# A change to a kernel

A Trainium2 kernel in Tile for eight cores. Each change is traced through the code before it is run; then its result is given, and at the end why.

## The inputs

From the reference program:

~~~python
D_MODEL = 1024
BATCH = 1
SEQ = 1024
DEPTH = 1
GRID_W = 64
WIN_R = 8
WIN_C = 16
NA_HEADS = 8
NA_HEAD_DIM = D_MODEL // 16
NA_WIDTH = NA_HEADS * NA_HEAD_DIM
GLA_HEADS = 4
GLA_DK = D_MODEL // 16
GLA_DV = D_MODEL // 8
GLA_KEY_WIDTH = GLA_HEADS * GLA_DK
GLA_VAL_WIDTH = GLA_HEADS * GLA_DV
GLA_RANK = 16
GLA_TAU = 16.0
HGRN_HEADS = 4
HGRN_DK = 128
HGRN_DV = D_MODEL // 8
HGRN_KEY_WIDTH = HGRN_HEADS * HGRN_DK
HGRN_VAL_WIDTH = HGRN_HEADS * HGRN_DV
CHUNK = 16
N_BRANCHES = 3
PROJ_SIZES = (NA_WIDTH, NA_WIDTH, NA_WIDTH,
              GLA_KEY_WIDTH, GLA_KEY_WIDTH, GLA_VAL_WIDTH, GLA_VAL_WIDTH, 2 * GLA_RANK,
              HGRN_KEY_WIDTH, 2 * HGRN_KEY_WIDTH, HGRN_VAL_WIDTH, HGRN_VAL_WIDTH,
              N_BRANCHES * D_MODEL)
PROJ_WIDTH = sum(PROJ_SIZES)
FFN_HIDDEN = ((8 * D_MODEL // 3 + 255) // 256) * 256
N_MOD = 6
RMS_EPS = 1e-6
NEG_INF = -1e30
F_FLOOR = 1e-30
kernel_name = 'hybrid_na_gla_hgrn2_encoder'
_drawn_inputs = setup_float32
def setup_float32(seed: int = 0) -> dict:
    key = jax.random.key(0)
    ks = jax.random.split(key, 24)
    nrm = lambda k, shape, scale: jax.random.normal(k, shape, jnp.float32) * scale
    return {
        'x': nrm(ks[0], (BATCH, SEQ, D_MODEL), 1.0),
        'c': nrm(ks[1], (BATCH, D_MODEL), 1.0),
        'w_ada': nrm(ks[2], (DEPTH, D_MODEL, N_MOD * D_MODEL), D_MODEL ** -0.5),
        'b_ada': nrm(ks[3], (DEPTH, N_MOD * D_MODEL), 0.02),
        'norm1_w': 1.0 + nrm(ks[4], (DEPTH, D_MODEL), 0.02),
        'w_in': nrm(ks[5], (DEPTH, D_MODEL, PROJ_WIDTH), D_MODEL ** -0.5),
        'na_rpb': nrm(ks[6], (DEPTH, NA_HEADS, 2 * WIN_R - 1, 2 * WIN_C - 1), 0.1),
        'gla_lr_up': nrm(ks[7], (DEPTH, 2, GLA_RANK, GLA_KEY_WIDTH), GLA_RANK ** -0.5),
        'gla_lr_bias': nrm(ks[8], (DEPTH, 2, GLA_KEY_WIDTH), 0.02),
        'gla_norm_w': 1.0 + nrm(ks[9], (DEPTH, GLA_DV), 0.02),
        'hgrn_lb_logits': nrm(ks[10], (DEPTH, 2 * HGRN_KEY_WIDTH), 1.0),
        'hgrn_norm_w': 1.0 + nrm(ks[11], (DEPTH, HGRN_DV), 0.02),
        'w_proj_na': nrm(ks[12], (DEPTH, NA_WIDTH, D_MODEL), NA_WIDTH ** -0.5),
        'w_proj_gla': nrm(ks[13], (DEPTH, GLA_VAL_WIDTH, D_MODEL), GLA_VAL_WIDTH ** -0.5),
        'w_proj_hgrn': nrm(ks[14], (DEPTH, HGRN_VAL_WIDTH, D_MODEL), HGRN_VAL_WIDTH ** -0.5),
        'w_out': nrm(ks[15], (DEPTH, D_MODEL, D_MODEL), D_MODEL ** -0.5),
        'norm2_w': 1.0 + nrm(ks[16], (DEPTH, D_MODEL), 0.02),
        'w_ffn_gate': nrm(ks[17], (DEPTH, D_MODEL, FFN_HIDDEN), D_MODEL ** -0.5),
        'w_ffn_up': nrm(ks[18], (DEPTH, D_MODEL, FFN_HIDDEN), D_MODEL ** -0.5),
        'w_ffn_down': nrm(ks[19], (DEPTH, FFN_HIDDEN, D_MODEL), FFN_HIDDEN ** -0.5),
        'final_norm_w': 1.0 + nrm(ks[20], (D_MODEL,), 0.02),
    }
def setup_float32(seed=0):
    import zlib
    import numpy as np
    out = dict(_drawn_inputs(seed))
    spreads = {}
    factors = {'norm1_w': 4.489,
     'na_rpb': 79.175,
     'gla_lr_bias': 22.076,
     'gla_norm_w': 25.45,
     'hgrn_norm_w': 26.31,
     'norm2_w': 17.354,
     'final_norm_w': 24.605}
    for name, (base, spread) in spreads.items():
        noise = np.random.default_rng([zlib.crc32(name.encode()), seed]).standard_normal(out[name].shape)
        drawn = base * np.exp(spread * noise) if base else spread * noise
        out[name] = __import__('jax').numpy.asarray(drawn.astype(out[name].dtype))
    for name, factor in factors.items():
        out[name] = (out[name] * factor).astype(out[name].dtype)
    return out
def setup_inputs():
    return {k: jnp.asarray(v).astype(jnp.bfloat16) for k, v in setup_float32(0).items()}
~~~

## The kernel

This version passes the check below. Parts that the changes do not touch are left out, as marked.

~~~python
import numpy as np
import ml_dtypes
import concourse.bass as bass
from concourse import mybir
from concourse.kernels.custom_comms.mesh import (
    tile_mesh_allgather_device,
    tile_mesh_alltoall_device,
)
BF = mybir.dt.bfloat16
F32 = mybir.dt.float32
U8 = mybir.dt.uint8
AF = mybir.ActivationFunctionType
OP = mybir.AluOpType
AX = mybir.AxisListType
CORES = ("core_a", "core_b", "hbm")
ALL = [list(range(8))]
D = 1024
FH = 2816
def input_shard_spec():
    return {
        "na_rpb": (None, CORES, None, None),
    }
def _consts():
# ... lines 24 to 29 left out
        for base, n, d0 in ((0, 896, -3), (896, 640, -2)):
# ... lines 31 to 40 left out
    rev = eye[::-1]
# ... lines 42 to 52 left out
    b = ml_dtypes.bfloat16
    return (
        dm.astype(b),
        np.concatenate([eye, rev, f64], 1).astype(b),
        perm.astype(b),
        lm.reshape(128, 192),
        eye,
    )
def kernel(tc, ins, outs):
    nc = tc.nc
    V, S, G, T, SP = nc.vector, nc.scalar, nc.gpsimd, nc.tensor, nc.sync
# ... lines 64 to 70 left out
    mod_g = nc.dram_tensor("mod_g", [4096], F32)
    rp_d = nc.dram_tensor("rp_d", [640], BF)
    pid = nc.partition_id()
    rev = pid // 4
    h4 = pid % 4
    w_in = ins["w_in"][0]
    wv = w_in.rearrange("(k p) n -> p k n", p=128)
    from contextlib import ExitStack
    es = ExitStack()
    with es:
        cst = es.enter_context(tc.sbuf_pool(name="cst", bufs=1))
        pp = es.enter_context(tc.psum_pool(name="pp", bufs=1))
        def bank(dt=F32, n=512):
            return pp.tile([128, n], dt, tag="a", bufs=4, name="ps_a")
        def bank2():
            return pp.tile([128, 640], F32, tag="s2", bufs=2, name="ps_s2")
        NB = 14
        wpool = es.enter_context(tc.sbuf_pool(name="wst", bufs=NB))
        cnt = {"alloc": 0, "rel": 0}
        def slot_tile():
            assert cnt["alloc"] - NB < cnt["rel"], "slot still in use"
            cnt["alloc"] += 1
            return wpool.tile([128, 4096], BF, tag="w", name="w")
        half = cst.tile([128, 16], F32, name="half")
        G.memset(half[:], -0.5)
        dmy = cst.tile([128, 1], F32, name="dmy")
        G.memset(dmy[:], 1.0)
        early = es.enter_context(ExitStack())
        ep = early.enter_context(tc.sbuf_pool(name="early", bufs=1))
        wa = slot_tile()[:, 0:2048].rearrange("p (k n) -> p k n", k=8)
        xr = [slot_tile()[:].rearrange("p (t n) -> p t n", t=4) for _ in range(2)]
        xT = [slot_tile()[:].rearrange("p (k n) -> p k n", k=8) for _ in range(2)]
        wfA = slot_tile()[:].rearrange("p (k n) -> p k n", k=8)
        wfB = slot_tile()[:, 0 : 8 * 336].rearrange("p (k n) -> p k n", k=8)
        wa2 = slot_tile()[:].rearrange("p (k n) -> p k n", k=8)
        wav = ins["w_ada"][0].rearrange("(k p) n -> p k n", p=128)
        man = tc.manual_schedule()
        man.__enter__()
        c8 = ep.tile([8, 128], BF, name="c8")
        SP.dma_start(out=c8[:], in_=ins["c"][0].rearrange("(k p) -> k p", p=128))
        for i in range(2):
            (S if i else SP).dma_start(
                out=wa[:, 4 * i : 4 * i + 4, :], in_=wav[:, 4 * i : 4 * i + 4, bass.ds(pid * 256, 256)]
            )
        idj = cst.tile([128, 384], BF, name="idj")
        G.dma_start(out=idj[:], in_=ij_d[:, :])
        I, J, F64 = idj[:, 0:128], idj[:, 128:256], idj[:, 256:384]
        ba = ep.tile([1, 256], BF, name="ba")
        G.dma_start(out=ba[:], in_=ins["b_ada"][:, bass.ds(pid * 256, 256)])
        eye8 = cst.tile([8, 8], F32, name="eye8")
        G.dma_start(out=eye8[:], in_=eye_d[0:8, 0:8])
        pm = cst.tile([128, 128], BF, name="pm")
        G.dma_start(out=pm[:], in_=perm_d[bass.ds(rev, 1), :, :].rearrange("o p n -> p (o n)"))
        nst = cst.tile([16, 128], BF, name="nst")
        G.dma_start(out=nst[0:8, :], in_=ins["norm1_w"][0].rearrange("(k p) -> k p", p=128))
        G.dma_start(out=nst[8:16, :], in_=ins["norm2_w"][0].rearrange("(k p) -> k p", p=128))
        rp = ep.tile([1, 2, 640], BF, name="rp")
        V.memset(rp[:], 0.0)
        G.dma_start(out=rp[:, 0, 64:529], in_=ins["na_rpb"][0].rearrange("o a b -> o (a b)"))
        lmk = cst.tile([128, 192], U8, name="lmk")
        G.dma_start(out=lmk[:], in_=lm_d[:, :])
        lru = cst.tile([16, 64], BF, name="lru")
# ... lines 133 to 138 left out
        lrb16 = cst.tile([128, 1], BF, name="lrb16")
# ... lines 140 to 147 left out
        G.tensor_tensor(out=dmy[:], in0=dmy[:], in1=half[:, 0:1], op=OP.pow)
        x = ins["x"][0]
        def load_x(t):
            row = rev * (7 - 2 * t) + t
            return SP.dma_start(out=xr[t // 4][:, t % 4, :], in_=x[bass.ds(row * 128, 128), :])
        for t in range(6):
            load_x(t)
        th = ep.tile([8, 128], F32, name="th")
        ca8 = ep.tile([8, 128], BF, name="ca8")
        S.activation(out=th[:], in_=c8[:], func=AF.Sigmoid)
        V.tensor_tensor(out=ca8[:], in0=th[:], in1=c8[:], op=OP.mult)
        psb = bank(BF, 1024)
        T.transpose(out=psb[:, 0:8], in_=ca8[:], identity=idj[0:8, 0:8])
        ca = cst.tile([128, 8], BF, name="ca")
        V.tensor_copy(out=ca[:], in_=psb[:, 0:8])
        ml = ep.tile([1, 256], F32, name="ml")
# ... lines 164 to 166 left out
        cnt["rel"] = 1
        gate = V.tensor_tensor(out=ml[:], in0=ps0[0:1, 0:256], in1=ba[:], op=OP.add)
        mrow = ep.tile([8, 256], F32, name="mrow")
        tile_mesh_allgather_device(tc, mrow[:], ml[:], "R p f -> S (R p) f", replica_groups=ALL)
        def after(inst, dep):
            tc.add_manual_dep(
                inst.ins, dep.ins.name,
                mybir.DependencyInfo(mybir.DependencyClass.Sync, mybir.DependencyReason.DATA),
                reason="bulk loads stay behind the modulation exchange",
            )
        after(load_x(6), gate)
        load_x(7)
        segs = [
            (wfA, 0, 3616 + pid * 128, 128),
            (wfA, 128, 3104 + h4 * 128, 128),
            (wfB, 320, 3072 + rev * 16, 16),
            (wfB, 192, 4640 + h4 * 128, 128),
            (wfB, 64, 2048 + h4 * 128, 128),
            (wfB, 0, 1024 + pid * 64, 64),
            (wfA, 256, 1536 + h4 * 64, 64),
            (wfA, 320, 1792 + h4 * 64, 64),
            (wfA, 384, pid * 64, 64),
            (wfA, 448, 512 + pid * 64, 64),
        ]
        xo = cst.tile([128, D], BF, name="xo")
        for i, (tl, dst, src, n) in enumerate(segs):
            SP.dma_start(out=tl[:, :, dst : dst + n], in_=wv[:, :, bass.ds(src, n)])
            if i == 5:
                SP.dma_start(out=xo[:], in_=x[bass.ds(pid * 128, 128), :])
        ssq = ep.tile([128, 16], F32, name="ssq")
        rst = ep.tile([128, 16], F32, name="rst")
        def rstd(dst, src, n, eps=1e-6):
            G.tensor_scalar(out=src, in0=src, scalar1=1.0 / n, scalar2=eps, op0=OP.mult, op1=OP.add)
            G.tensor_tensor(out=dst, in0=src, in1=half[:, 0 : src.shape[1]], op=OP.pow)
        junk = ep.tile([128, D], BF, name="junk")
        junk2 = ep.tile([128, D], BF, name="junk2")
        def sumsq(eng, src, col):
            if eng is S:
                S.activation(out=junk[:], in_=src, func=AF.Square, accum_out=ssq[:, col : col + 1])
            else:
                V.scalar_tensor_tensor(
                    out=junk2[:], in0=src, scalar=1.0, in1=src, op0=OP.mult, op1=OP.mult,
                    accum_out=ssq[:, col : col + 1],
                )
        xoT = ep.tile([128, 8, 128], BF, name="xoT")
        def trans(src, col, dst, pmat):
            dg = ep.tile([128, 128], BF, name="dg", bufs=4)
            V.tensor_scalar_mul(out=dg[:], in0=pmat, scalar1=rst[:, col : col + 1])
            for g in range(2):
                ps = bank()
                for kk in range(4):
                    k = g * 4 + kk
                    T.matmul(
                        ps[:, kk * 128 : kk * 128 + 128],
                        lhsT=src[:, k * 128 : k * 128 + 128], rhs=dg[:], start=True, stop=True,
                    )
                o = dst(g)
                i = ps[:].rearrange("p (k n) -> p k n", k=4)
                if g == 0 or col % 2:
                    S.copy(out=o, in_=i)
                else:
                    V.tensor_copy(out=o, in_=i)
        def xsrc(t):
            return xo[:] if t == 8 else xr[t // 4][:, t % 4, :]
        def stats(*grp):
            for t in grp:
                sumsq(S if t % 2 else V, xsrc(t), t)
            rstd(rst[:, grp[0] : grp[-1] + 1], ssq[:, grp[0] : grp[-1] + 1], D)
        def xtrans(t):
            trans(xsrc(t), t, lambda g: xT[t // 4][:, g * 4 : g * 4 + 4, (t % 4) * 128 : (t % 4) * 128 + 128], pm[:])
        hT = xT
        def modulate(hf):
            for k in range(8):
                V.tensor_scalar(out=hT[hf][:, k, :], in0=xT[hf][:, k, :], scalar1=A1[:, k : k + 1],
                                scalar2=ab[:, k : k + 1], op0=OP.mult, op1=OP.add)
        stats(0, 1)
        stats(2, 3)
        rfl = rp[:, 0, 64:529]
        rfa = rfl.ap
        V.tensor_copy(
            out=rp[:, 1, 64:529],
            in_=bass.AP(rfl.tensor, rfl.offset + 464, [list(rfa[0]), [-1, 465]]),
        )
        SP.dma_start(out=rp_d[:].rearrange("(o n) -> o n", o=1),
                    in_=rp[:, bass.ds(rev, 1), :].rearrange("p o n -> p (o n)"))
        bia = cst.tile([128, 1536], BF, name="bia")
        braw = cst.tile([128, 896], BF, name="braw")
        msk = cst.tile([128, 1536], BF, name="msk")
        base = rp_d[:]
        for q in range(2):
            SP.dma_start(
                out=braw[q * 64 : q * 64 + 64, :],
                in_=bass.AP(
                    base.tensor,
                    base.offset + (64 + 15 - 63 + (1 - q) * 31),
                    [[1, 64], [31, 14], [1, 64]],
                ),
            )
        SP.dma_start(out=msk[:], in_=dm_d[bass.ds(rev, 1), :, :].rearrange("o p n -> p (o n)"))
        SP.dma_start(out=wa2[:], in_=wav[:, :, bass.ds(2048 + pid * 512, 512)])
        xtrans(0)
        xtrans(1)
        stats(4, 5)
        xtrans(2)
        xtrans(3)
        ab = cst.tile([128, 48], F32, name="ab")
        nwc = cst.tile([128, 16], F32, name="nwc")
        A1 = cst.tile([128, 8], F32, name="A1")
        A2 = cst.tile([128, 8], F32, name="A2")
        psb = bank(BF, 1024)
        T.transpose(out=psb[:, 0:8], in_=nst[0:8, :], identity=idj[0:8, 0:8])
        V.tensor_copy(out=nwc[:, 0:8], in_=psb[:, 0:8])
        ps = bank()
        for j in range(2):
            T.transpose(out=ps[:, j * 8 : j * 8 + 8], in_=mrow[:, j * 128 : j * 128 + 128], identity=eye8[:])
        V.tensor_copy(out=ab[:, 0:16].rearrange("p (r j) -> p j r", j=2),
                      in_=ps[:, 0:16].rearrange("p (j r) -> p j r", j=2))
        V.scalar_tensor_tensor(out=A1[:], in0=ab[:, 8:16], scalar=1.0, in1=nwc[:, 0:8], op0=OP.add, op1=OP.mult)
        modulate(0)
        stats(6, 7)
        xtrans(4)
        xtrans(5)
        xtrans(6)
        xtrans(7)
        modulate(1)
        cnt["rel"] = 3
        stats(8)
        trans(xo[:], 8, lambda g: xoT[:, g * 4 : g * 4 + 4, :], I)
        hoT = cst.tile([128, 8, 128], BF, name="hoT")
        for k in range(8):
            G.tensor_scalar(out=hoT[:, k, :], in0=xoT[:, k, :], scalar1=A1[:, k : k + 1],
                            scalar2=ab[:, k : k + 1], op0=OP.mult, op1=OP.add)
        gv = ins["w_ffn_gate"][0].rearrange("(k p) n -> p k n", p=128)
        uv = ins["w_ffn_up"][0].rearrange("(k p) n -> p k n", p=128)
        dv = ins["w_ffn_down"][0].rearrange("(k p) n -> p k n", p=128)
        wov = ins["w_out"][0].rearrange("(k p) n -> p k n", p=128)
        specs = []
        for c0 in [2560, 5152] + [5664 + 512 * j for j in range(6)]:
            specs.append((wv[:, :, c0 : c0 + 512], 8, 512))
        for n in ("w_proj_na", "w_proj_gla", "w_proj_hgrn"):
            specs.append((ins[n][0].rearrange("(k p) n -> p k n", p=128), 4, D))
        for i in range(2):
            specs.append((wov[:, 4 * i : 4 * i + 4, :], 4, D))
        for j0 in range(0, 22, 4):
            nj = min(4, 22 - j0)
            for vw in (gv, uv):
                specs.append((vw[:, :, j0 * 128 : (j0 + nj) * 128], 8, nj * 128))
        for j0 in range(0, 22, 4):
            nj = min(4, 22 - j0)
            specs.append((dv[:, j0 : j0 + nj, :], nj, D))
        wts = []
        def pump():
            while len(wts) < len(specs) and cnt["alloc"] - NB < cnt["rel"]:
                src, k, n = specs[len(wts)]
                t = slot_tile()[:, 0 : k * n].rearrange("p (k n) -> p k n", k=k)
                SP.dma_start(out=t, in_=src)
                wts.append(t)
        def release(n=1):
            cnt["rel"] += n
            pump()
        pump()
        early.close()
        lin = es.enter_context(ExitStack())
        lp = lin.enter_context(tc.sbuf_pool(name="lin", bufs=1, reuse_waits="tile"))
        W = (1024, 512)
        qr = [lp.tile([128, W[b]], BF, name=f"qr{b}") for b in range(2)]
        qP = [lp.tile([128, W[b]], BF, name=f"qP{b}") for b in range(2)]
        kS = [lp.tile([128, 1024], BF, name=f"kS{b}") for b in range(2)]
        Tl = [{1 << n: lp.tile([128, W[b] >> n], F32, name=f"T{b}_{n}") for n in range(8)} for b in range(2)]
        S32 = [lp.tile([128, 256], BF, name=f"S32{b}") for b in range(2)]
        PT = [lp.tile([128, 8, 128], BF, name=f"PT{b}") for b in range(2)]
        vt = lp.tile([128, 8, 336], BF, name="vt")
# ... lines 339 to 343 left out
        send = cst.tile([128, 8, 320], BF, name="send")
        qz = lp.tile([128, D], BF, name="qz")
        kq = lp.tile([128, D], BF, name="kq")
        G.memset(qz[0:64, :], 0.0)
        nwb = cst.tile([128, 256], BF, name="nwb")
        G.dma_start(out=nwb[:, 0:128], in_=ins["gla_norm_w"][0:1, :].partition_broadcast(128))
        G.dma_start(out=nwb[:, 128:256], in_=ins["hgrn_norm_w"][0:1, :].partition_broadcast(128))
        lrb = cst.tile([128, 1], F32, name="lrb")
        nwh = cst.tile([128, 256], F32, name="nwh")
        def proj(c0, hf):
            ps = bank()
            for k in range(8):
                T.matmul(ps[:], lhsT=wfA[:, k, c0 : c0 + 128], rhs=hT[hf][:, k, :], start=k == 0, stop=k == 7)
            return ps
        ml2 = lp.tile([1, 512], F32, name="ml2")
        ba2 = lp.tile([1, 512], BF, name="ba2")
        G.dma_start(out=ba2[:], in_=ins["b_ada"][:, bass.ds(2048 + pid * 512, 512)])
        mrow2 = lp.tile([8, 512], F32, name="mrow2")
        a = Tl[0][1]
        for hf in range(2):
            sl = slice(hf * 512, hf * 512 + 512)
            ps = proj(0, hf)
            sg = lp.tile([128, 512], F32, tag="sg", name="sg", bufs=2)
            S.activation(out=sg[:], in_=ps[:], func=AF.Sigmoid)
            V.tensor_scalar_max(out=a[:, sl], in0=sg[:], scalar1=1e-30)
            S.activation(out=kS[0][:, sl], in_=ps[:], func=AF.Sigmoid, scale=-1.0)
        for hf in range(2):
            sl = slice(hf * 512, hf * 512 + 512)
            ps = proj(128, hf)
            sg = lp.tile([128, 512], F32, tag="sg", name="sg", bufs=2)
            S.activation(out=sg[:], in_=ps[:], func=AF.Sigmoid)
            V.tensor_tensor(out=qr[0][:, sl], in0=ps[:], in1=sg[:], op=OP.mult)
            V.tensor_tensor(out=qP[0][:, sl], in0=qr[0][:, sl], in1=a[:, sl], op=OP.mult)
        def vproj(c):
            ps = bank()
            for k in range(8):
                T.matmul(ps[:, 0:336], lhsT=hT[c // 4][:, k, (c % 4) * 128 : (c % 4) * 128 + 128],
                         rhs=wfB[:, k, :], start=k == 0, stop=k == 7)
            S.copy(out=vt[:, c, :], in_=ps[:, 0:336])
        def kc(br, c):
            return kS[br][:, c * 128 : c * 128 + 128]
        def qc(src, br, c):
            b0 = c * 128 if br == 0 else (c % 4) * 128
            return src[br][:, b0 : b0 + 128]
        def small(level, src, br):
            ps = bank()
            for c in range(8):
                kk, qq = kc(br, c), qc(src, br, c)
                o = c * 32
                for b in range(4):
                    T.matmul(ps[32 * b : 32 * b + 32, o : o + 32],
                             lhsT=kk[:, 32 * b : 32 * b + 32], rhs=qq[:, 32 * b : 32 * b + 32],
                             start=True, stop=True, tile_position=(0, 32 * b))
            V.copy_predicated(
                out=S32[br][:].rearrange("p (n i) -> p n i", i=32),
# ... lines 399 to 401 left out
        def update(h, br):
            nb = W[br] // (2 * h)
            tl = Tl[br][h]
            tv = tl[:].rearrange("p (n t) -> p n t", t=2)
            qv = qP[br][:].rearrange("p (n t h) -> p n t h", t=2, h=h)[:, :, 1, :]
            V.tensor_tensor(out=qv, in0=qv, in1=tv[:, :, 0:1].to_broadcast([128, nb, h]), op=OP.mult)
            for o in range(1024 // W[br]):
                kv = kS[br][:, o * W[br] : (o + 1) * W[br]].rearrange("p (n t h) -> p n t h", t=2, h=h)[:, :, 0, :]
                V.tensor_tensor(out=kv, in0=kv, in1=tv[:, :, 1:2].to_broadcast([128, nb, h]), op=OP.mult)
            G.tensor_tensor(out=Tl[br][2 * h][:], in0=tv[:, :, 0], in1=tv[:, :, 1], op=OP.mult)
        def lin_levels(br):
            small(0, qr, br)
            yield
            small(1, qP, br)
            yield
            for n in range(4):
                update(1 << n, br)
                small(n + 2, qP, br)
                yield
            update(16, br)
            for b in range(4):
                G.tensor_copy(out=PT[br][32 * b : 32 * b + 32, :, 32 * b : 32 * b + 32],
                              in_=S32[br][32 * b : 32 * b + 32, :].rearrange("p (c i) -> p c i", c=8))
            ps = bank()
            for c in range(8):
                kk, qq = kc(br, c), qc(qP, br, c)
                o = c * 32
                for b in (0, 64):
                    T.matmul(ps[b : b + 32, o : o + 32], lhsT=kk[:, b : b + 32],
                             rhs=qq[:, b + 32 : b + 64], start=True, stop=True, tile_position=(0, b))
            for b in (0, 64):
                S.copy(out=PT[br][b : b + 32, :, b + 32 : b + 64],
                       in_=ps[b : b + 32, 0:256].rearrange("p (c i) -> p c i", c=8))
            yield
            update(32, br)
            ps = bank()
            for c in range(8):
                kk, qq = kc(br, c), qc(qP, br, c)
                T.matmul(ps[0:64, c * 64 : c * 64 + 64], lhsT=kk[:, 0:64], rhs=qq[:, 64:128],
                         start=True, stop=True)
            S.copy(out=PT[br][0:64, :, 64:128], in_=ps[0:64, :].rearrange("p (c i) -> p c i", c=8))
            yield
            update(64, br)
        KT = [lp.tile([128, 8, 128], BF, name=f"KT{b}") for b in range(2)]
        Sb = [lp.tile([128, 8, 128], BF, name=f"Sb{b}") for b in range(2)]
        st = [[lp.tile([128, 128], F32, name=f"st{br}{i}") for i in range(2)] for br in range(2)]
        vs = [slice(192, 320), slice(64, 192)]
        so = [192, 64]
        def lin_out(br):
# ... lines 451 to 455 left out
            for c0, c1 in ((0, 4), (4, 7)):
                ps = bank()
                for c in range(c0, c1):
                    T.matmul(ps[:, (c - c0) * 128 : (c - c0 + 1) * 128], lhsT=KT[br][:, c, :],
                             rhs=vt[:, c, vs[br]], start=True, stop=True)
                for c in range(c0, c1):
                    p = ps[:, (c - c0) * 128 : (c - c0 + 1) * 128]
                    cur, nxt = st[br][c % 2], st[br][(c + 1) % 2]
                    tcol = c if br == 0 else c % 4
                    if c == 0:
                        V.tensor_copy(out=nxt[:], in_=p)
                    else:
                        V.scalar_tensor_tensor(out=nxt[:], in0=cur[:], scalar=Tl[br][128][:, tcol : tcol + 1],
                                               in1=p, op0=OP.mult, op1=OP.add)
                    if br == 1 and c == 3:
                        V.tensor_copy(out=nxt[64:128, :], in_=nxt[0:64, :])
                        V.memset(nxt[0:64, :], 0.0)
                    S.copy(out=Sb[br][:, c + 1, :], in_=nxt[:])
            yield
            for c in range(8):
                ps = bank()
                T.matmul(ps[:, 0:128], lhsT=PT[br][:, c, :], rhs=vt[:, c, vs[br]], start=True, stop=c == 0)
                if c:
                    T.matmul(ps[:, 0:128], lhsT=qc(qP, br, c), rhs=Sb[br][:, c, :], start=False, stop=True)
                slot = rev * (7 - 2 * c) + c
                S.copy(out=send[:, bass.ds(slot, 1), so[br] : so[br] + 128],
                       in_=ps[:, 0:128].unsqueeze(1))
                if c % 4 == 3:
                    yield
        lrT = lp.tile([16, D], BF, name="lrT")
        def gla_qk(hf):
            ps = proj(256, hf)
            o = slice(hf * 64, hf * 64 + 64)
            S.mul(out=qr[1][o, :], in_=ps[0:64, :], mul=0.125)
            V.tensor_copy(out=kS[1][o, hf * 512 : 512 + hf * 512], in_=ps[64:128, :])
        def gla_decay():
            V.tensor_copy(out=lrb[:], in_=lrb16[:])
            psb = bank(BF, 1024)
            for c in range(8):
                T.transpose(out=psb[0:16, c * 128 : c * 128 + 128], in_=vt[:, c, 320:336], identity=I)
            V.tensor_copy(out=lrT[:], in_=psb[0:16, :])
            zp = bank()
            for hf in range(2):
                T.matmul(zp[hf * 64 : hf * 64 + 64, :], lhsT=lru[:],
                         rhs=lrT[:, hf * 512 : hf * 512 + 512], start=True, stop=True)
            za = lp.tile([128, 512], F32, tag="sg", bufs=2, name="za")
            zb = lp.tile([128, 512], F32, tag="sg", bufs=2, name="zb")
            S.activation(out=za[:], in_=zp[:], func=AF.Abs, bias=lrb[:])
            V.tensor_scalar(out=zb[:], in0=zp[:], scalar1=lrb[:], scalar2=0.0, op0=OP.add, op1=OP.min)
            S.activation(out=za[:], in_=za[:], func=AF.Exp, scale=-1.0)
            S.activation(out=za[:], in_=za[:], func=AF.Ln, bias=1.0)
            V.tensor_tensor(out=zb[:], in0=zb[:], in1=za[:], op=OP.subtract)
            S.activation(out=Tl[1][1][:], in_=zb[:], func=AF.Exp, scale=1.0 / 16)
            V.tensor_tensor(out=qP[1][:], in0=qr[1][:], in1=Tl[1][1][:], op=OP.mult)
        def na_qk(hf):
            sl = slice(hf * 512, hf * 512 + 512)
            ps = proj(384, hf)
            S.mul(out=qz[64:128, sl], in_=ps[0:64, :], mul=0.125)
            V.tensor_copy(out=kq[:, sl], in_=ps[:])
        nm = lp.tile([128, 8], F32, name="nm")
        sm = lp.tile([128, 8], F32, name="sm")
        ri = lp.tile([128, 8], F32, name="ri")
        def na_win(t):
            if t < 2:
                return 0, 4, (3 - t) * 128
            if t > 5:
                return 4, 4, (7 - t) * 128
            return t - 2, 5, 896
        naP = {}
        def na_a(t):
# ... lines 526 to 535 left out
            P = lp.tile([128, 640], BF, name="P", bufs=2)
# ... lines 537 to 539 left out
        def na_b(t):
            lo, nk, b0 = na_win(t)
            w = nk * 128
            P = naP[t]
            V.reciprocal(out=ri[:, t : t + 1], in_=sm[:, t : t + 1])
            psb = bank(BF, 1024)
            for j in range(nk):
                T.transpose(out=psb[:, j * 128 : j * 128 + 128], in_=P[:, j * 128 : j * 128 + 128], identity=I)
            Pt = lp.tile([128, 640], BF, name="Pt", bufs=2)
            V.tensor_copy(out=Pt[:, 0:w], in_=psb[:, 0:w])
            naP[t] = Pt
        def na_c(t):
            lo, nk, b0 = na_win(t)
            Pt = naP[t]
            po = bank()
            for j in range(nk):
                T.matmul(po[:, 0:64], lhsT=Pt[:, j * 128 : j * 128 + 128], rhs=vt[:, lo + j, 0:64],
                         start=j == 0, stop=j == nk - 1)
            slot = rev * (7 - 2 * t) + t
            S.mul(out=send[:, bass.ds(slot, 1), 0:64], in_=po[:, 0:64].unsqueeze(1), mul=ri[:, t : t + 1])
        Gt = cst.tile([128, D], BF, name="Gt")
        gt = cst.tile([128, 3072], BF, name="gt")
        def gates(i):
            w = wts[i]
            ps = bank()
            for k in range(8):
                T.matmul(ps[:], lhsT=hoT[:, k, :], rhs=w[:, k, :], start=k == 0, stop=k == 7)
            release()
            if i < 2:
                t1 = cst.tile([128, 512], F32, name="t1")
                S.activation(out=t1[:], in_=ps[:], func=AF.Tanh, scale=0.5)
                V.scalar_tensor_tensor(out=t1[:], in0=t1[:], scalar=1.0, in1=ps[:], op0=OP.add, op1=OP.mult)
                G.tensor_tensor(
                    out=Gt[:, i * 512 : i * 512 + 512].rearrange("p (h n) -> p h n", h=4),
                    in0=t1[:].rearrange("p (h n) -> p h n", h=4),
                    in1=nwh[:, i * 128 : i * 128 + 128].unsqueeze(1).to_broadcast([128, 4, 128]),
                    op=OP.mult,
                )
            else:
                S.activation(out=gt[:, (i - 2) * 512 : (i - 1) * 512], in_=ps[:], func=AF.Tanh, scale=0.5)
        H = lin_levels(0)
        for c in range(8):
            vproj(c)
            next(H)
        gla_qk(0)
        gla_qk(1)
        next(H, None)
        ps0 = bank()
        for k in range(8):
            T.matmul(ps0[0:1, :], lhsT=ca[:, k : k + 1], rhs=wa2[:, k, :], start=k == 0, stop=k == 7)
        V.tensor_tensor(out=ml2[:], in0=ps0[0:1, :], in1=ba2[:], op=OP.add)
        tile_mesh_allgather_device(tc, mrow2[:], ml2[:], "R p f -> S (R p) f", replica_groups=ALL)
        gla_decay()
        V.tensor_tensor(out=bia[:, 0:896], in0=braw[:], in1=msk[:, 0:896], op=OP.min)
        V.tensor_tensor(out=bia[:, 896:1536], in0=braw[:, 128:768], in1=msk[:, 896:1536], op=OP.min)
        V.tensor_scalar_mul(out=nwh[:], in0=nwb[:], scalar1=0.5)
        na_qk(0)
        na_qk(1)
        release(5)
        HO = lin_out(0)
        GL = lin_levels(1)
        next(HO)
        next(GL)
        next(HO)
        next(GL)
        na_a(0)
        next(HO)
        next(GL)
        na_a(1)
        na_b(0)
        next(HO)
        next(GL)
        na_c(0)
        t = 1
        for _ in range(4):
            na_a(t + 1)
            na_b(t)
            next(GL)
            na_c(t)
            t += 1
        next(GL, None)
        psb = bank(BF, 1024)
        T.transpose(out=psb[:, 0:16], in_=nst[:], identity=idj[0:16, 0:16])
        V.tensor_copy(out=nwc[:, 8:16], in_=psb[:, 8:16])
        ps = bank()
        for j in range(4):
            T.transpose(out=ps[:, j * 8 : j * 8 + 8], in_=mrow2[:, j * 128 : j * 128 + 128], identity=eye8[:])
        V.tensor_copy(out=ab[:, 16:48].rearrange("p (r j) -> p j r", j=4),
                      in_=ps[:, 0:32].rearrange("p (j r) -> p j r", j=4))
        V.scalar_tensor_tensor(out=A2[:], in0=ab[:, 32:40], scalar=1.0, in1=nwc[:, 8:16], op0=OP.add, op1=OP.mult)
        G.dma_start(out=mod_g[:].rearrange("(r f) -> r f", r=8), in_=mrow2[:])
        GO = lin_out(1)
        for i in range(4):
            if t < 7:
                na_a(t + 1)
            na_b(t)
            next(GO, None)
            if t >= 6:
                gates(t - 6)
            na_c(t)
            t += 1
            if t > 7:
                break
        for _ in GO:
            pass
        lin.close()
        wk = es.enter_context(tc.sbuf_pool(name="wk", bufs=1, reuse_waits="tile"))
        recv = wk.tile([128, 8, 320], BF, name="recv")
        tile_mesh_alltoall_device(tc, recv[:], send[:], replica_groups=ALL)
        g1b = wk.tile([128, D], F32, name="g1b")
        G.dma_start(out=g1b[:], in_=mod_g[0:1024].rearrange("(o n) -> o n", o=1).partition_broadcast(128))
        g2b = wk.tile([128, D], F32, name="g2b")
        G.dma_start(out=g2b[:], in_=mod_g[3072:4096].rearrange("(o n) -> o n", o=1).partition_broadcast(128))
        fnw = wk.tile([128, D], BF, name="fnw")
# ... lines 654 to 660 left out
        yT = wk.tile([128, 3, 4, 128], BF, name="yT")
        rna = wk.tile([128, 8, 64], BF, name="rna")
        V.tensor_copy(out=rna[:], in_=recv[:, :, 0:64])
        pscs = []
        for br, o in ((0, 64), (1, 192)):
            ps = bank()
            T.matmul(ps[:], lhsT=I, rhs=recv[:, 0:4, o : o + 128], start=True, stop=False)
            T.matmul(ps[:], lhsT=J, rhs=recv[:, 4:8, o : o + 128], start=False, stop=True)
            pscs.append(ps)
        psn = bank()
        for f in range(4):
            T.matmul(psn[:, f * 128 : f * 128 + 128], lhsT=rna[:, 2 * f : 2 * f + 2, :].rearrange("p a b -> p (a b)"),
                     rhs=I if f < 2 else J, start=True, stop=True)
        ss = wk.tile([128, 8], F32, name="ss")
        rs = wk.tile([128, 8], F32, name="rs")
        y = wk.tile([128, D], BF, name="y")
        for br in range(2):
            sq = wk.tile([128, 512], F32, name="sq", bufs=2)
            S.activation(out=sq[:], in_=pscs[br][:], func=AF.Square)
            V.tensor_reduce(out=ss[:, br * 4 : br * 4 + 4], in_=sq[:].rearrange("p (h n) -> p h n", h=4),
                            axis=AX.X, op=OP.add)
            rstd(rs[:, br * 4 : br * 4 + 4], ss[:, br * 4 : br * 4 + 4], 128)
        S.copy(out=yT[:, 0, :, :], in_=psn[:].rearrange("p (k n) -> p k n", k=4))
        mb = {}
        def wproj(b, n):
            sl = slice(n * 512, n * 512 + 512)
            ps = bank()
            for k in range(4):
                T.matmul(ps[:], lhsT=yT[:, b, k, :], rhs=wp[b][:, k, sl], start=k == 0, stop=k == 3)
            m = wk.tile([128, 512], BF, name=f"m{b}{n}")
            V.scalar_tensor_tensor(out=m[:], in0=gt[:, b * 1024 + n * 512 : b * 1024 + n * 512 + 512],
                                   scalar=1.0, in1=ps[:], op0=OP.add, op1=OP.mult)
            mb[b, n] = m
# ... lines 694 to 710 left out
        mT = wk.tile([128, 8, 128], BF, name="mT")
# ... lines 712 to 718 left out
        x1 = wk.tile([128, D], F32, name="x1")
        s2 = wk.tile([128, 8], F32, name="s2")
        jk = wk.tile([128, D], BF, name="jk")
        def resid(ps, n, gb, dst, prev, sc):
            sl = slice(n * 512, n * 512 + 512)
            V.tensor_tensor(out=dst[:, sl], in0=ps, in1=gb[:, sl], op=OP.mult)
            V.tensor_tensor(out=dst[:, sl], in0=dst[:, sl], in1=prev[:, sl], op=OP.add)
            S.activation(out=jk[:, sl], in_=dst[:, sl], func=AF.Square, accum_out=s2[:, sc + n : sc + n + 1])
# ... lines 727 to 733 left out
        V.tensor_tensor(out=s2[:, 2:3], in0=s2[:, 0:1], in1=s2[:, 1:2], op=OP.add)
        rstd(s2[:, 3:4], s2[:, 2:3], D)
        hn = wk.tile([128, D], BF, name="hn")
        V.tensor_scalar_mul(out=hn[:], in0=x1[:], scalar1=s2[:, 3:4])
        psb = bank(BF, 1024)
        for k in range(8):
            T.transpose(out=psb[:, k * 128 : k * 128 + 128], in_=hn[:, k * 128 : k * 128 + 128], identity=I)
        h2 = wk.tile([128, 8, 128], BF, name="h2")
# ... lines 742 to 748 left out
        fT = wk.tile([128, 22, 128], BF, name="fT")
        wi = 13
        for j0 in range(0, 22, 4):
# ... lines 752 to 763 left out
            sgl = wk.tile([128, 512], BF, name="sgl", bufs=2)
# ... lines 765 to 778 left out
        x2 = wk.tile([128, D], F32, name="x2")
        for n in range(2):
            resid(pd[n][:], n, g2b, x2, x1, 4)
        V.tensor_tensor(out=s2[:, 6:7], in0=s2[:, 4:5], in1=s2[:, 5:6], op=OP.add)
        rstd(s2[:, 7:8], s2[:, 6:7], D)
        of = wk.tile([128, D], BF, name="of")
        V.scalar_tensor_tensor(out=of[:], in0=x2[:], scalar=s2[:, 7:8], in1=fnw[:], op0=OP.mult, op1=OP.mult)
# ... lines 786 to 795 left out
~~~

## The check

Each version is built for the chip and then run in the instruction-level simulator with its race detector on. The run must end, and the outputs must be finite and agree with the reference within bounds. A version can fail by a data race, a semaphore race, a deadlock, NaN or inf, wrong values, a read of memory that it has not written, or a refusal by the build. The simulator fills memory that was never written with NaN and refuses most reads of bytes that still belong to an earlier tile. Tile gives a tile its slot at its first write; tiles of one tag take their slots in the order in which the code first writes them, while other ready work may be reordered; a deadlock over slots is found when the kernel is built.

## Change 1, to the kernel above

~~~diff
--- before.py
+++ after.py
@@ -84,7 +84,7 @@
             return pp.tile([128, n], dt, tag="a", bufs=4, name="ps_a")
         def bank2():
             return pp.tile([128, 640], F32, tag="s2", bufs=2, name="ps_s2")
-        NB = 14
+        NB = 13
         wpool = es.enter_context(tc.sbuf_pool(name="wst", bufs=NB))
         cnt = {"alloc": 0, "rel": 0}
         def slot_tile():
@@ -96,7 +96,7 @@
         dmy = cst.tile([128, 1], F32, name="dmy")
         G.memset(dmy[:], 1.0)
         early = es.enter_context(ExitStack())
-        ep = early.enter_context(tc.sbuf_pool(name="early", bufs=1))
+        ep = early.enter_context(tc.sbuf_pool(name="early", bufs=1, side="right"))
         wa = slot_tile()[:, 0:2048].rearrange("p (k n) -> p k n", k=8)
         xr = [slot_tile()[:].rearrange("p (t n) -> p t n", t=4) for _ in range(2)]
         xT = [slot_tile()[:].rearrange("p (k n) -> p k n", k=8) for _ in range(2)]
@@ -199,50 +199,84 @@
             G.tensor_scalar(out=src, in0=src, scalar1=1.0 / n, scalar2=eps, op0=OP.mult, op1=OP.add)
             G.tensor_tensor(out=dst, in0=src, in1=half[:, 0 : src.shape[1]], op=OP.pow)
         junk = ep.tile([128, D], BF, name="junk")
-        junk2 = ep.tile([128, D], BF, name="junk2")
+        xoT = ep.tile([128, 8, 128], BF, name="xoT")
+        junk2 = xoT[:].rearrange("p k n -> p (k n)")
         def sumsq(eng, src, col):
             if eng is S:
                 S.activation(out=junk[:], in_=src, func=AF.Square, accum_out=ssq[:, col : col + 1])
             else:
                 V.scalar_tensor_tensor(
-                    out=junk2[:], in0=src, scalar=1.0, in1=src, op0=OP.mult, op1=OP.mult,
+                    out=junk2, in0=src, scalar=1.0, in1=src, op0=OP.mult, op1=OP.mult,
                     accum_out=ssq[:, col : col + 1],
                 )
         xoT = ep.tile([128, 8, 128], BF, name="xoT")
-        def trans(src, col, dst, pmat):
+        def dgm(col, pmat):
             dg = ep.tile([128, 128], BF, name="dg", bufs=4)
             V.tensor_scalar_mul(out=dg[:], in0=pmat, scalar1=rst[:, col : col + 1])
+            return dg
+        def tmm(src, dg):
+            pss = []
             for g in range(2):
-                ps = bank()
+                ps = bank() if g else bank2()
                 for kk in range(4):
                     k = g * 4 + kk
                     T.matmul(
                         ps[:, kk * 128 : kk * 128 + 128],
                         lhsT=src[:, k * 128 : k * 128 + 128], rhs=dg[:], start=True, stop=True,
                     )
-                o = dst(g)
-                i = ps[:].rearrange("p (k n) -> p k n", k=4)
-                if g == 0 or col % 2:
-                    S.copy(out=o, in_=i)
+                pss.append(ps)
+            return pss
+        def evac(pss, col, dst):
+            for g in range(2):
+                i = pss[g][:, 0:512].rearrange("p (k n) -> p k n", k=4)
+                if g == 0 or col % 4 == 3:
+                    S.copy(out=dst(g), in_=i)
                 else:
-                    V.tensor_copy(out=o, in_=i)
+                    V.tensor_copy(out=dst(g), in_=i)
         def xsrc(t):
             return xo[:] if t == 8 else xr[t // 4][:, t % 4, :]
         def stats(*grp):
             for t in grp:
                 sumsq(S if t % 2 else V, xsrc(t), t)
             rstd(rst[:, grp[0] : grp[-1] + 1], ssq[:, grp[0] : grp[-1] + 1], D)
-        def xtrans(t):
-            trans(xsrc(t), t, lambda g: xT[t // 4][:, g * 4 : g * 4 + 4, (t % 4) * 128 : (t % 4) * 128 + 128], pm[:])
+        def xdst(t):
+            return lambda g: xT[t // 4][:, g * 4 : g * 4 + 4, (t % 4) * 128 : (t % 4) * 128 + 128]
         hT = xT
         def modulate(hf):
             for k in range(8):
-                V.tensor_scalar(out=hT[hf][:, k, :], in0=xT[hf][:, k, :], scalar1=A1[:, k : k + 1],
-                                scalar2=ab[:, k : k + 1], op0=OP.mult, op1=OP.add)
+                if k % 8 in (3, 6, 7):
+                    S.activation(out=hT[hf][:, k, :], in_=xT[hf][:, k, :], func=AF.Identity,
+                                 scale=A1[:, k : k + 1], bias=ab[:, k : k + 1])
+                else:
+                    V.tensor_scalar(out=hT[hf][:, k, :], in0=xT[hf][:, k, :], scalar1=A1[:, k : k + 1],
+                                    scalar2=ab[:, k : k + 1], op0=OP.mult, op1=OP.add)
         stats(0, 1)
         stats(2, 3)
         rfl = rp[:, 0, 64:529]
         rfa = rfl.ap
+        d0, d1 = dgm(0, pm[:]), dgm(1, pm[:])
+        p0, p1 = tmm(xsrc(0), d0), tmm(xsrc(1), d1)
+        d2, d3 = dgm(2, pm[:]), dgm(3, pm[:])
+        evac(p0, 0, xdst(0))
+        evac(p1, 1, xdst(1))
+        p2, p3 = tmm(xsrc(2), d2), tmm(xsrc(3), d3)
+        stats(4, 5)
+        evac(p2, 2, xdst(2))
+        evac(p3, 3, xdst(3))
+        ab = cst.tile([128, 48], F32, name="ab")
+        nwc = cst.tile([128, 16], F32, name="nwc")
+        A1 = cst.tile([128, 8], F32, name="A1")
+        A2 = cst.tile([128, 8], F32, name="A2")
+        psb = bank(BF, 1024)
+        T.transpose(out=psb[:, 0:16], in_=nst[:], identity=idj[0:16, 0:16])
+        V.tensor_copy(out=nwc[:], in_=psb[:, 0:16])
+        ps = bank()
+        for j in range(2):
+            T.transpose(out=ps[:, j * 8 : j * 8 + 8], in_=mrow[:, j * 128 : j * 128 + 128], identity=eye8[:])
+        V.tensor_copy(out=ab[:, 0:16].rearrange("p (r j) -> p j r", j=2),
+                      in_=ps[:, 0:16].rearrange("p (j r) -> p j r", j=2))
+        V.scalar_tensor_tensor(out=A1[:], in0=ab[:, 8:16], scalar=1.0, in1=nwc[:, 0:8], op0=OP.add, op1=OP.mult)
+        modulate(0)
         V.tensor_copy(
             out=rp[:, 1, 64:529],
             in_=bass.AP(rfl.tensor, rfl.offset + 464, [list(rfa[0]), [-1, 465]]),
@@ -264,38 +298,26 @@
             )
         SP.dma_start(out=msk[:], in_=dm_d[bass.ds(rev, 1), :, :].rearrange("o p n -> p (o n)"))
         SP.dma_start(out=wa2[:], in_=wav[:, :, bass.ds(2048 + pid * 512, 512)])
-        xtrans(0)
-        xtrans(1)
-        stats(4, 5)
-        xtrans(2)
-        xtrans(3)
-        ab = cst.tile([128, 48], F32, name="ab")
-        nwc = cst.tile([128, 16], F32, name="nwc")
-        A1 = cst.tile([128, 8], F32, name="A1")
-        A2 = cst.tile([128, 8], F32, name="A2")
-        psb = bank(BF, 1024)
-        T.transpose(out=psb[:, 0:8], in_=nst[0:8, :], identity=idj[0:8, 0:8])
-        V.tensor_copy(out=nwc[:, 0:8], in_=psb[:, 0:8])
-        ps = bank()
-        for j in range(2):
-            T.transpose(out=ps[:, j * 8 : j * 8 + 8], in_=mrow[:, j * 128 : j * 128 + 128], identity=eye8[:])
-        V.tensor_copy(out=ab[:, 0:16].rearrange("p (r j) -> p j r", j=2),
-                      in_=ps[:, 0:16].rearrange("p (j r) -> p j r", j=2))
-        V.scalar_tensor_tensor(out=A1[:], in0=ab[:, 8:16], scalar=1.0, in1=nwc[:, 0:8], op0=OP.add, op1=OP.mult)
-        modulate(0)
-        stats(6, 7)
-        xtrans(4)
-        xtrans(5)
-        xtrans(6)
-        xtrans(7)
-        modulate(1)
-        cnt["rel"] = 3
-        stats(8)
-        trans(xo[:], 8, lambda g: xoT[:, g * 4 : g * 4 + 4, :], I)
+        def half1():
+            d4, d5 = dgm(4, pm[:]), dgm(5, pm[:])
+            stats(6, 7)
+            p4, p5 = tmm(xsrc(4), d4), tmm(xsrc(5), d5)
+            evac(p4, 4, xdst(4))
+            evac(p5, 5, xdst(5))
+            d6, d7 = dgm(6, pm[:]), dgm(7, pm[:])
+            p6, p7 = tmm(xsrc(6), d6), tmm(xsrc(7), d7)
+            evac(p6, 6, xdst(6))
+            evac(p7, 7, xdst(7))
+            modulate(1)
+            cnt["rel"] = 3
         hoT = cst.tile([128, 8, 128], BF, name="hoT")
-        for k in range(8):
-            G.tensor_scalar(out=hoT[:, k, :], in0=xoT[:, k, :], scalar1=A1[:, k : k + 1],
-                            scalar2=ab[:, k : k + 1], op0=OP.mult, op1=OP.add)
+        def own():
+            stats(8)
+            d8 = dgm(8, I)
+            evac(tmm(xo[:], d8), 8, lambda g: xoT[:, g * 4 : g * 4 + 4, :])
+            for k in range(8):
+                G.tensor_scalar(out=hoT[:, k, :], in0=xoT[:, k, :], scalar1=A1[:, k : k + 1],
+                                scalar2=ab[:, k : k + 1], op0=OP.mult, op1=OP.add)
         gv = ins["w_ffn_gate"][0].rearrange("(k p) n -> p k n", p=128)
         uv = ins["w_ffn_up"][0].rearrange("(k p) n -> p k n", p=128)
         dv = ins["w_ffn_down"][0].rearrange("(k p) n -> p k n", p=128)
@@ -324,8 +346,6 @@
         def release(n=1):
             cnt["rel"] += n
             pump()
-        pump()
-        early.close()
         lin = es.enter_context(ExitStack())
         lp = lin.enter_context(tc.sbuf_pool(name="lin", bufs=1, reuse_waits="tile"))
         W = (1024, 512)
@@ -360,15 +380,13 @@
         G.dma_start(out=ba2[:], in_=ins["b_ada"][:, bass.ds(2048 + pid * 512, 512)])
         mrow2 = lp.tile([8, 512], F32, name="mrow2")
         a = Tl[0][1]
-        for hf in range(2):
+        def hgrn_proj(hf):
             sl = slice(hf * 512, hf * 512 + 512)
             ps = proj(0, hf)
             sg = lp.tile([128, 512], F32, tag="sg", name="sg", bufs=2)
             S.activation(out=sg[:], in_=ps[:], func=AF.Sigmoid)
             V.tensor_scalar_max(out=a[:, sl], in0=sg[:], scalar1=1e-30)
             S.activation(out=kS[0][:, sl], in_=ps[:], func=AF.Sigmoid, scale=-1.0)
-        for hf in range(2):
-            sl = slice(hf * 512, hf * 512 + 512)
             ps = proj(128, hf)
             sg = lp.tile([128, 512], F32, tag="sg", name="sg", bufs=2)
             S.activation(out=sg[:], in_=ps[:], func=AF.Sigmoid)
@@ -489,7 +507,6 @@
             S.mul(out=qr[1][o, :], in_=ps[0:64, :], mul=0.125)
             V.tensor_copy(out=kS[1][o, hf * 512 : 512 + hf * 512], in_=ps[64:128, :])
         def gla_decay():
-            V.tensor_copy(out=lrb[:], in_=lrb16[:])
             psb = bank(BF, 1024)
             for c in range(8):
                 T.transpose(out=psb[0:16, c * 128 : c * 128 + 128], in_=vt[:, c, 320:336], identity=I)
@@ -577,10 +594,23 @@
                 )
             else:
                 S.activation(out=gt[:, (i - 2) * 512 : (i - 1) * 512], in_=ps[:], func=AF.Tanh, scale=0.5)
+        hgrn_proj(0)
+        half1()
+        pump()
+        vproj(0)
+        vproj(1)
+        hgrn_proj(1)
         H = lin_levels(0)
-        for c in range(8):
+        next(H)
+        next(H)
+        for c in range(2, 8):
             vproj(c)
             next(H)
+        own()
+        V.tensor_copy(out=lrb[:], in_=lrb16[:])
+        V.tensor_tensor(out=bia[:, 0:896], in0=braw[:], in1=msk[:, 0:896], op=OP.min)
+        V.tensor_tensor(out=bia[:, 896:1536], in0=braw[:, 128:768], in1=msk[:, 896:1536], op=OP.min)
+        V.tensor_scalar_mul(out=nwh[:], in0=nwb[:], scalar1=0.5)
         gla_qk(0)
         gla_qk(1)
         next(H, None)
@@ -590,9 +620,6 @@
         V.tensor_tensor(out=ml2[:], in0=ps0[0:1, :], in1=ba2[:], op=OP.add)
         tile_mesh_allgather_device(tc, mrow2[:], ml2[:], "R p f -> S (R p) f", replica_groups=ALL)
         gla_decay()
-        V.tensor_tensor(out=bia[:, 0:896], in0=braw[:], in1=msk[:, 0:896], op=OP.min)
-        V.tensor_tensor(out=bia[:, 896:1536], in0=braw[:, 128:768], in1=msk[:, 896:1536], op=OP.min)
-        V.tensor_scalar_mul(out=nwh[:], in0=nwb[:], scalar1=0.5)
         na_qk(0)
         na_qk(1)
         release(5)
@@ -643,6 +670,7 @@
         for _ in GO:
             pass
         lin.close()
+        early.close()
         wk = es.enter_context(tc.sbuf_pool(name="wk", bufs=1, reuse_waits="tile"))
         recv = wk.tile([128, 8, 320], BF, name="recv")
         tile_mesh_alltoall_device(tc, recv[:], send[:], replica_groups=ALL)
~~~

### Trace

1. The hunks in order.
- `NB` goes from 14 to 13: tag "w", 8192 bytes per partition per slot, and the limit in `slot_tile` and `pump`.
- `early` gets `side="right"`.
- `junk2` becomes a view of a first `xoT` tile, while the old line creating a second `xoT` stays.
- `trans` splits into `dgm`, `tmm` and `evac`, and `tmm` uses `bank2` (tag "s2") for g = 0. `modulate` sends k = 3, 6, 7 to ScalarE.
- The first-half transposes, `A1`, a full 16-row `nwc` and `modulate(0)` move ahead of the `rp` reversal and its DMAs. Second-half work becomes `half1`, and tile 8 becomes `own`.
- `pump()` and `early.close()` move later. `hgrn_proj` merges two loops. `lrb`, `bia` and `nwh` move earlier, and `H` is stepped differently.

2. Two `xoT` tiles share one tag in a pool with `bufs=1`. Can the second wait on the first for ever, or overwrite live bytes? `junk2` is bound to the first, while `own` closes over the name, hence the second. The first is written by the VectorE `sumsq` for t = 0, 2, 4, 6 and, inside `stats(8)`, t = 8. Nothing reads it. The second is first written by `evac(tmm(xo[:], d8), 8, ...)`, after `stats(8)` in code order, so every access to the first precedes that write and the slot passes on. g = 0 fills k 0..3 and g = 1 fills k 4..7 before the hoT loop reads them. The view has shape [128, 1024], matching `src`. There is no cycle and no unwritten read.

3. Does SBUF still fit, now that early and lin live together? Bytes per partition, with each tile rounded to 32.
- wst: 13 x 8192 = 106496.
- cst: small tiles up to `ca` 1792, xo 2048, bia 3072, braw 1792, msk 3072, ab/nwc/A1/A2 320, hoT 2048, send 5120, nwb 512, lrb 32, nwh 1024, Gt 2048, gt 6144, t1 2048. Sum 31072.
- early: c8 256, ba 512, rp 2560, th 512, ca8 256, ml 1024, mrow 1024, ssq and rst 128, junk 2048, xoT 2048, dg 1024. Sum 11392.
- lin: qr 3072, qP 3072, kS 4096, Tl 8160 + 4096, S32 1024, PT 4096, vt 5376, qz and kq 4096, ml2 2048, ba2 1024, mrow2 2048, sg 4096, KT 4096, Sb 4096, st 2048, lrT 2048, nm/sm/ri 96, P and Pt 5120. Sum 63808.
- Total 212768. The Trainium skill's SBUF page leaves about 208 KiB, which is 212992. That leaves hardly any room.

The old version held 114688 + 31072 + 63808 = 209568 at this point. Left-out lines could hold another small tile, but every SBUF name used in the printed code has a printed allocation. The sum fits, narrowly.

4. Pool order: lin opens after early and `lin.close()` comes before `early.close()`, so nesting holds even on one side. `dgm` in `own` is the last allocation from `ep`, well before the close. wk opens afterwards.

5. Slot counter. The initial allocations are wa, two xr, two xT, wfA, wfB and wa2: 8. At the first `pump()`, `half1` has set rel = 3, so alloc runs to 16 and specs 0..7 load. Five go to fresh slots and three to wa, xr0 and xr1. The last readers of xr are `tmm` for t = 4..7, all in `half1`; xT still holds its slots. `release(5)` gives rel = 8, alloc 21 and specs 0..12. By then `vproj`, `gla_qk`, `na_qk` and the wa2 matmul are all written. Gates 0..7 need wts 0..7, the projections need 8..10, and w_out needs 11 and 12: present. Eight gate releases give rel = 16, alloc 29 and 21 specs, enough for `wi = 13`. The FFN loop body is partly left out. Releasing the three projections and two w_out pieces would bring 26 specs, which covers the first down weight, index 25, on entry.

6. PSUM tags in `tmm`: p0 and p1 take both s2 slots and two of the four "a" slots. `evac(p0)` and `evac(p1)` stand before `tmm` of 2 and 3, and likewise 4, 5 before 6, 7. No third s2 tile is written before its predecessor's reader in code order. The four pieces cover columns 0..511, 2048 bytes, one bank; `evac` slices `[:, 0:512]`. Two s2 tiles of two banks plus four "a" tiles make eight banks. The ScalarE copy and the VectorE copy read different tiles, hence different banks.

7. dg has 4 buffers. d0..d3 use all four; d4 follows `tmm` of 0, and d8 follows `tmm` of 4. Statistics: d0..d3 follow `stats(0,1)` and `stats(2,3)`; d4 and d5 follow `stats(4,5)`; d6 and d7 follow `stats(6,7)` in `half1`; d8 follows `stats(8)`. All rst columns are written first.

8. `modulate` on ScalarE computes Identity(scale * x + bias) with [128,1] fp32 operands, the form the Trainium skill's ScalarE page gives for an ACTIVATE. In-place elements coincide exactly, and VectorE and ScalarE take disjoint k. `A1` and `ab` are assigned before the first call. `mrow` comes from the earlier allgather.

9. `nwc`: `nst` rows 0..15 are both loaded, the identity is 16 by 16, and output columns 0..15 are copied. The later second transpose rewrites nwc[:, 8:16] with the same values.

10. `rp` reversal: it reads row 0 after the memset and DMA, and is still followed by the rp_d store, the braw loads, msk and wa2 on SP in the same order. `bia` later reads braw and msk, queued on SP ahead of pump's weights, so a pump DMA waiting for a slot cannot hold them up. `lrb` and `nwh` read lrb16 (its load is left out) and nwb, whose DMAs are written above.

11. Body order: `hgrn_proj(0)` needs hT[0], modulated. `half1` completes hT[1] before `hgrn_proj(1)`. `vproj(0)` and `vproj(1)` use hT[0]. Each sg tile is read out before the third needs a slot. `lin_levels` has eight yields (two small, four updates, the 32-block, the 64-block). Two `next` calls plus six for c = 2..7 make eight, and the later `next(H, None)` runs `update(64, 0)`. The first `small` starts after both halves of qr, qP and kS exist, and all vt chunks exist before `lin_out`.

12. hoT is written in `own`, before any `gates`. `trans` and `xtrans` have no remaining printed caller.

13. Weighing: no order, slot or value fault appears in the printed lines. The riskiest new access is the second `xoT` in a one-buffer tag, closed by `stats(8)` standing first in `own`. The residual risk is space, with hardly any room by the count above and some lines left out. The forecast is that the version passes, with a build refusal for space as the main alternative.

Verdict before the run: it passes the check (chance of passing: 82 in 100).

### Result

The version passed the check.

## Why change 1 passed

A near version read memory that it had not written, or went out of bounds:

~~~text
concourse.bass_interp.WorkerFailure: Worker process crashed during simulation: 1 (exit code 1), 2 (exit code 1), 3 (exit code 1), 4 (exit code 1), 5 (exit code 1), 6 (exit code 1), 7 (exit code 1), 8 (exit code 1)
Worker 1 raised RuntimeError: Attempt to read data for sbuf tensor rst_307 (id: 46) accessed memory that's potentially conflicting with
- rst_201 (line 197, id: 33)
(The other workers' errors are in this exception's `raised`, and on stderr.)
~~~

From that version to this one:

~~~diff
--- before.py
+++ after.py
@@ -282,75 +282,4 @@
             in_=bass.AP(rfl.tensor, rfl.offset + 464, [list(rfa[0]), [-1, 465]]),
         )
-        segs = [
-            (wfA, 0, 3616 + pid * 128, 128),
-            (wfA, 128, 3104 + h4 * 128, 128),
-            (wfB, 320, 3072 + rev * 16, 16),
-            (wfB, 192, 4640 + h4 * 128, 128),
-            (wfB, 64, 2048 + h4 * 128, 128),
-            (wfB, 0, 1024 + pid * 64, 64),
-            (wfA, 256, 1536 + h4 * 64, 64),
-            (wfA, 320, 1792 + h4 * 64, 64),
-            (wfA, 384, pid * 64, 64),
-            (wfA, 448, 512 + pid * 64, 64),
-        ]
-        xo = cst.tile([128, D], BF, name="xo")
-        for i, (tl, dst, src, n) in enumerate(segs):
-            SP.dma_start(out=tl[:, :, dst : dst + n], in_=wv[:, :, bass.ds(src, n)])
-            if i == 5:
-                SP.dma_start(out=xo[:], in_=x[bass.ds(pid * 128, 128), :])
-        ssq = ep.tile([128, 16], F32, name="ssq")
-        rst = ep.tile([128, 16], F32, name="rst")
-        def rstd(dst, src, n, eps=1e-6):
-            G.tensor_scalar(out=src, in0=src, scalar1=1.0 / n, scalar2=eps, op0=OP.mult, op1=OP.add)
-            G.tensor_tensor(out=dst, in0=src, in1=half[:, 0 : src.shape[1]], op=OP.pow)
-        junk = ep.tile([128, D], BF, name="junk")
-        xoT = ep.tile([128, 8, 128], BF, name="xoT")
-        junk2 = xoT[:].rearrange("p k n -> p (k n)")
-        def sumsq(eng, src, col):
-            if eng is S:
-                S.activation(out=junk[:], in_=src, func=AF.Square, accum_out=ssq[:, col : col + 1])
-            else:
-                V.scalar_tensor_tensor(
-                    out=junk2, in0=src, scalar=1.0, in1=src, op0=OP.mult, op1=OP.mult,
-                    accum_out=ssq[:, col : col + 1],
-                )
-        def trans(src, col, dst, pmat):
-            dg = ep.tile([128, 128], BF, name="dg", bufs=4)
-            V.tensor_scalar_mul(out=dg[:], in0=pmat, scalar1=rst[:, col : col + 1])
-            for g in range(2):
-                ps = bank()
-                for kk in range(4):
-                    k = g * 4 + kk
-                    T.matmul(
-                        ps[:, kk * 128 : kk * 128 + 128],
-                        lhsT=src[:, k * 128 : k * 128 + 128], rhs=dg[:], start=True, stop=True,
-                    )
-                o = dst(g)
-                i = ps[:].rearrange("p (k n) -> p k n", k=4)
-                if g == 0 or col % 2:
-                    S.copy(out=o, in_=i)
-                else:
-                    V.tensor_copy(out=o, in_=i)
-        def xsrc(t):
-            return xo[:] if t == 8 else xr[t // 4][:, t % 4, :]
-        def stats(*grp):
-            for t in grp:
-                sumsq(S if t % 2 else V, xsrc(t), t)
-            rstd(rst[:, grp[0] : grp[-1] + 1], ssq[:, grp[0] : grp[-1] + 1], D)
-        def xtrans(t):
-            trans(xsrc(t), t, lambda g: xT[t // 4][:, g * 4 : g * 4 + 4, (t % 4) * 128 : (t % 4) * 128 + 128], pm[:])
-        hT = xT
-        def modulate(hf):
-            for k in range(8):
-                V.tensor_scalar(out=hT[hf][:, k, :], in0=xT[hf][:, k, :], scalar1=A1[:, k : k + 1],
-                                scalar2=ab[:, k : k + 1], op0=OP.mult, op1=OP.add)
-        stats(0, 1)
-        stats(2, 3)
-        rfl = rp[:, 0, 64:529]
-        rfa = rfl.ap
-        V.tensor_copy(
-            out=rp[:, 1, 64:529],
-            in_=bass.AP(rfl.tensor, rfl.offset + 464, [list(rfa[0]), [-1, 465]]),
-        )
         SP.dma_start(out=rp_d[:].rearrange("(o n) -> o n", o=1),
                     in_=rp[:, bass.ds(rev, 1), :].rearrange("p o n -> p (o n)"))
~~~

The easiest place to break it is a second tile under one tag of the one-buffer pool `ep`, because a closure follows the rebound name. The near version had a second copy of the statistics block after the `rp` reversal, including `rst = ep.tile([128, 16], F32, name="rst")` and only `stats(0, 1)` and `stats(2, 3)`. The diff has this one hunk, so the rest of the near version is the same as here, and `stats(4, 5)` had already written columns 4 and 5 of the earlier tile. The later `dgm(4, pm[:])` then read column 4 of the new `rst`, whose bytes no write had taken over. The message names `rst_307` against `rst_201` and no column, but columns 4 and 5 are the only ones that a `dgm` reads from the new tile with no write to them before.

Here `rst` is created once. Each `dgm` follows the `stats` call that fills its column in that same tile.

The surviving repeat, `xoT`, is harmless. The first tile serves only as `junk2`, which nothing reads. The second gets all eight k from `evac(tmm(xo[:], d8), 8, ...)` before the `G.tensor_scalar` loop reads it. The deciding rule comes from the check as stated above and from the message: the simulator refuses most reads of bytes that still belong to an earlier tile.

On a chip. No chip run of this version is shown, and a pass in the simulator leaves that open.

The trace in hindsight. The forecast was right. Step 2 decided it, by following the rebound `xoT` to its full write in `own`; step 7 closed the `rst` columns by naming the `stats` call before each `dgm`. Recounting steps 3, 5, 6 and 11 gives the same figures: 212768 bytes, 8, 16, 21 and 29 allocations, eight banks, eight yields. One name in the printed code is not bound there: `wproj` reads `wp`, which no printed line binds. The other steps hold. The pass settles the open doubt over space, which rested on left-out lines adding no tile beyond the little room left. The release count in the FFN part of step 5 also rested on left-out lines, and the run ended without trouble there.

To carry over. When a block that allocates tiles is repeated or moved in a one-buffer pool, check for each rebound name that every column a later closure reads was written to the newest tile, not to the one before it.
